# A change to a kernel

A Trainium2 kernel in raw Bass. Each change is traced through the code before it is run; then its result is given, and at the end why.

## The inputs

From the reference program:

~~~python
D_MODEL = 1024
BATCH = 1
SEQ = 512
DEPTH = 2
CHUNK = 64
HEAD_DIM = 64
ROT_DIM = HEAD_DIM // 4
ROPE_THETA = 500000.0
N_HEADS_A = 6
N_HEADS_B = 5
N_HEADS_C = 5
WIDTH_A = N_HEADS_A * HEAD_DIM
WIDTH_B = N_HEADS_B * HEAD_DIM
WIDTH_C = N_HEADS_C * HEAD_DIM
MIX_WIDTH = WIDTH_A + WIDTH_B + WIDTH_C
IDX_HEADS = 8
IDX_DIM = 64
TOPK_MAX = 256
PREV_CHUNKS = 8
BAND = (PREV_CHUNKS + 1) * CHUNK
REL_CLIP = 128
Q_BLOCK = 128
N_BRANCH = 3
FFN_HIDDEN = -(-8 * D_MODEL // (3 * 256)) * 256
RMS_EPS = 1e-6
FORGET_BIAS_LO = 2.0
FORGET_BIAS_HI = 6.0
SPLIT_SIZES = (WIDTH_A, WIDTH_A, WIDTH_A, IDX_HEADS * IDX_DIM, IDX_DIM, IDX_HEADS,
               3 * WIDTH_B, 3 * WIDTH_C, N_HEADS_C, N_BRANCH * D_MODEL)
IN_WIDTH = sum(SPLIT_SIZES)
CTX_LEN = 256
GRID_W = 64
POOL_WIDTH = 512
POOL_WINDOWS = (2, 4, 8, 16)
POOL_GROUPS = len(POOL_WINDOWS)
POOL_GC = POOL_WIDTH // POOL_GROUPS
N_HEADS = 4
V_DIM = 2 * HEAD_DIM
QK_WIDTH = N_HEADS * 2 * HEAD_DIM
ROPE_BASE = 10000.0
def setup_inputs(seed=0):
    out = dict(first_inputs(seed))
    for name, value in second_inputs(seed + 1).items():
        if name != "x":
            out[name + "_2"] = value
    return out
def setup_inputs(seed=0):
    import zlib
    import numpy as np
    out = dict(_drawn_inputs(seed))
    spreads = {}
    factors = {'ada_b': 3.679,
     'norm1_g': 4.099,
     'rel_bias': 3.373,
     'g_mix_2': 7.047,
     'g_mlp_2': 3.836,
     'lam_q2_2': 5.216,
     'g_subln_2': 8.0}
    for name, (base, spread) in spreads.items():
        noise = np.random.default_rng([zlib.crc32(name.encode()), seed]).standard_normal(out[name].shape)
        drawn = base * np.exp(spread * noise) if base else spread * noise
        out[name] = __import__('jax').numpy.asarray(drawn.astype(out[name].dtype))
    for name, factor in factors.items():
        out[name] = (out[name] * factor).astype(out[name].dtype)
    return out
~~~

## The kernel

This version passes the check below. Parts that the changes do not touch are left out, as marked.

~~~python
from contextlib import ExitStack
import numpy as np
import concourse.bass as bass
from concourse import mybir
from concourse.alu_op_type import AluOpType as ALU
F32 = mybir.dt.float32
F32R = mybir.dt.float32r
BF16 = mybir.dt.bfloat16
I32 = mybir.dt.int32
ACT = mybir.ActivationFunctionType
AX = mybir.AxisListType
P = 128
D = 1024
KT = D // P
T = 512
TT = T // P
TC = 256
TA = TC + T
HD = 64
# ... lines 20 to 24 left out
HA, HB, HC, HI = 6, 5, 5, 8
# ... lines 26 to 46 left out
DEPTH = 2
# ... lines 48 to 60 left out
CHUNKS1 = ((0, 8), (8, 8), (16, 6))
# ... lines 62 to 66 left out
    def up(self, *key):
        self.value += self.step
        self.counts[key] = self.value
        return self.sem, self.step
    def note(self, *key):
        self.counts[key] = self.value
    def at(self, *key):
        return self.sem, self.counts.get(key, self.step)
class Map:
    def __init__(self, nc, at):
        self.nc, self.at = nc, at
    def take(self, name, shape, dt=F32):
        size = int(np.prod(shape[1:])) * (2 if dt == BF16 else 4)
        t = self.nc.alloc_sbuf_tensor_at(name, shape, dt, offset=self.at)
        self.at += -(-size // 32) * 32
        return t
# ... lines 83 to 92 left out
    for L in range(DEPTH):
# ... lines 94 to 134 left out
    def matrix(key, w, c0, cols, kt=KT, r0=0):
# ... lines 136 to 162 left out
        for t0, nt in CHUNKS1:
# ... lines 164 to 173 left out
    for L in range(DEPTH):
# ... lines 175 to 203 left out
def program(nc, counts, a):
# ... lines 205 to 208 left out
    top = Map(nc, SBUF0)
    X = top.take("x", [P, KT, TA])
    raw = top.take("raw_weights", [P, RAW, SLOT])
    whi = top.take("weights_hi", [P, 2, SLOT], F32R)
    wlo = top.take("weights_lo", [P, 2, SLOT], F32R)
    cst = top.take("constants", [P, 6, P])
    ident, perm, meanm, dup, dupperm, sel = (cst[:, n, :] for n in range(6))
    identb = top.take("identity_bf16", [P, P], BF16)
    causal = top.take("causal_bf16", [P, P], BF16)
    eps = top.take("eps", [P, 1])
    cond = top.take("cond", [P, KT, 32])
    cond_in = top.take("cond_in", [P, 3, KT])
    cond_sigmoid = top.take("cond_sigmoid", [P, 3, KT])
    mod = top.take("mod", [P, 48, 3])
    ada_bias = top.take("ada_bias", [P, 2 * DEPTH, 48])
# ... lines 224 to 229 stand in the diff
    ropec = one.take("rope_cos", [P, T])
    ropes = one.take("rope_sin", [P, T])
    pcol = one.take("layer_columns", [P, 2 * KT + len(TILES) + 3 * KT])
    wicol = one.take("index_weights", [P, TT, HI])
    stat = one.take("softmax_stats", [P, 4, 4])
# ... lines 235 to 241 stand in the diff
    angle = tmp1.take("angle", [P, T])
    turns = tmp1.take("turns", [P, T])
    mix = Map(nc, one.at)
    oh = mix.take("o_hi", [P, 9, T], F32R)
    ol = mix.take("o_lo", [P, 9, T], F32R)
    att = Map(nc, mix.at)
# ... lines 248 to 254 left out
    gat = Map(nc, mix.at)
    yh = gat.take("y_hi", [P, KT, T], F32R)
    yl = gat.take("y_lo", [P, KT, T], F32R)
    work_out = Map(nc, gat.at).take("squares_out", [P, 3, T])
    gate = gat.take("gates", [P, 6, T])
    ffn = Map(nc, one.at)
# ... lines 261 to 263 left out
    work1 = ffn.take("squares", [P, 3, T])
    two = Map(nc, top.at)
    gh = two.take("h2_hi", [P, KT, TA], F32R)
    gl = two.take("h2_lo", [P, KT, TA], F32R)
    cos2 = two.take("axial_cos", [P, T])
# ... lines 269 to 275 stand in the diff
    gf2 = two.take("norm_g2", [P, KT])
    att2 = Map(nc, two.at)
    q_t = att2.take("q2", [P, NH2, TA])
    k_t = att2.take("k2", [P, NH2, TA])
# ... lines 280 to 284 left out
    window = att2.take("windows", [P, 2, UPAD])
    w_pool = ada_rows[:].rearrange("p a n -> p (a n)").rearrange("p (g d) -> p g d", g=4)
    ffn2 = Map(nc, two.at)
    uh2 = ffn2.take("hidden2_hi", [P, 8, TA], F32R)
# ... lines 289 to 294 stand in the diff
    bg = pcol[:, 2 * KT + len(TILES):]
    z, F = (frow[0:HC, n, :] for n in range(2))
# ... lines 297 to 299 left out
    for n, (key, kt, cols, pieces) in enumerate(order):
# ... lines 301 to 303 left out
    loaded = {n: signal(f"loaded_{n}", 16) for n in
              ("cond", "const", "causal", "ada_bias", "pos", "rope", "x", "ctx", "negsel", "cols", "diagonals", "g1",
               "axial", "cols2", "pool", "g2")}
# ... lines 307 to 310 left out
    meaned, swapped, scored, turned = (signal(n) for n in ("squares_summed", "swapped", "scored", "turned"))
    weighted, aside = signal("values_weighted"), signal("aside_done")
    moved, squared, rooted, h_hi = (signal(n) for n in ("moved_out", "squared", "rooted", "h_rounded"))
    ada_moved, probs, probt_out, biased = (signal(n) for n in ("ada_row_out", "probabilities", "prob_t_out", "bias_made"))
    o_hi, hid_hi, act_misc = signal("o_rounded"), signal("hidden_rounded"), signal("act_aside")
    paired, inverted, scaled, h_lo = (signal(n) for n in ("squares_paired", "inverted", "scaled", "h_split"))
    mod_done, roped, indexed, found = (signal(n) for n in ("mod_done", "roped", "indexed", "found"))
    masked, maxed, normed, o_lo = (signal(n) for n in ("masked", "maxed", "normed", "o_split"))
    hid_lo, summed, dve_misc = signal("hidden_split"), signal("residual_added"), signal("dve_aside")
    rope_a, rope_b, gated = signal("rope_product_a"), signal("rope_product_b"), signal("gated")
    def part_of(work, n, x0, x1):
        at = 0 if work.shape[-1] == TA else TC
        return work[:, n, x0 - at:x1 - at]
    def sync_engine():
        for n, (key, kt, cols, pieces) in enumerate(order):
# ... lines 326 to 336 left out
        for k in range(KT):
            sync.wait_ge(*summed.at("final", k))
            sync.dma_start(out[k], X[:, k, TC:TA]).then_inc(*stored.up(k))
# ... lines 340 to 342 left out
        for n, (key, kt, cols, pieces) in enumerate(order):
# ... lines 344 to 357 left out
    def tensor_engine():
        free = [dve_misc.at("init")] * 8
# ... lines 360 to 395 left out
        def product(out, stationary, moving, first, last, shared=False):
# ... lines 397 to 405 left out
        pending, second_half = {}, {}
        def linear(key, w, c, h, cuts, banks, rows=None, k0=0):
# ... lines 408 to 438 left out
        def norm(segs, work, which, l):
            for s, (x0, x1, h0, m) in enumerate(segs):
                bk, n = 7 - s, x1 - x0
                tensor.wait_ge(*free[bk])
                tensor.wait_ge(*paired.at(which, l, s, KT - 2))
                tensor.matmul(bank[bk][:, 0:n], meanm, part_of(work, 0, x0, x1), start=True, stop=False)
            for s, (x0, x1, h0, m) in enumerate(segs):
                bk, n = 7 - s, x1 - x0
                tensor.wait_ge(*squared.at(which, l, s, KT - 1))
                tensor.matmul(bank[bk][:, 0:n], meanm, part_of(work, 1, x0, x1), start=False,
                              stop=True).then_inc(*meaned.up(which, l, s))
                free[bk] = scaled.at(which, l, s, KT - 1)
            if which in ("norm1", "norm2"):
                finish(ada_steps(which, l))
            if which not in ("final1", "final"):
                for k in range(KT):
# ... lines 455 to 460 stand in the diff
            tensor.matmul(bank[bk][:, 0:n], matrix, x, start=True, stop=True).then_inc(*swapped.up(*key))
            free[bk] = rope_a.at(*key)
# ... lines 463 to 630 left out
        def residual(key, l, h, segs, ready, i0=0):
            cuts = [(h0, h0 + x1 - x0) for x0, x1, m, h0 in segs]
            for i in range(i0, 4):
                w = split_slab((l, *key, i))
                if i == i0:
                    pending.update(ready)
                for c in range(2):
                    n = 2 * i + c
                    banks = [n % 4] if len(segs) == 1 else [2 * (n % 3), 2 * (n % 3) + 1]
                    linear((l, *key, n), w, c * P, h, cuts, banks)
                    for s, bk in enumerate(banks):
                        free[bk] = summed.at(l, *key, n, s)
                tile.note("slab", l, *key, i)
        def feed(l):
            trickle = ada_steps("feed", l) if l == DEPTH - 1 else iter(())
            for t0, nt in CHUNKS1:
                for t in range(t0, t0 + nt):
# ... lines 648 to 652 left out
                        linear((l, "ffn", t, 0), w, 0, (hh, hl), [(0, T)], [2 * q])
                        linear((l, "ffn", t, 1), w, P, (hh, hl), [(0, T)], [2 * q + 1])
                    free[2 * q], free[2 * q + 1] = dve_misc.at(l, "silu", t), hid_lo.at(l, t)
# ... lines 656 to 661 stand in the diff
            norm([(TC, TA, 0, 0)], work1, "norm1", l)
            index(l)
            for kind in KINDS:
# ... lines 665 to 667 left out
            residual(("out",), l, (yh, yl), [(TC, TA, 0, 0)], {k: [o_lo.at(l, "y", k)] for k in range(KT)})
            norm([(TC, TA, 0, 0)], work_out, "norm2", l)
            feed(l)
        def attend2(L, last, segs, value_tile, swap2):
# ... lines 672 to 772 left out
                        ins.then_inc(*tile.up(L, "out2", n))
# ... lines 774 to 777 left out
            def extra(n):
                nonlocal ring
                late = []
                for kind, m in TILES2[n]:
# ... lines 782 to 802 left out
                    else:
# ... lines 804 to 808 left out
                        for c0, c1 in (TOK, CTX) if kind == "k" else reversed(segs):
                            bk, seg = 3 + ring % 3, "tok" if c0 else "ctx"
                            ring += 1
                            tensor.wait_ge(*free[bk])
                            for k in range(KT):
# ... lines 814 to 819 left out
                                if k == KT - 1:
                                    ins.then_inc(*tile.up(L, "in2", part, m, seg))
# ... lines 822 to 849 left out
        def second_layer(L):
# ... lines 851 to 863 left out
                        yield
            def swap2(part, n, bk):
# ... lines 866 to 872 stand in the diff
            tile.note("slab", L, "qk", 0)
            tensor.wait_ge(*loaded["axial"].at())
# ... lines 875 to 884 left out
            outs = [(TC, TA, 1, TC)] if last else [(TC, TA, 1, TC), (0, TC, 2, 0)]
            residual(("out2",), L, (gh, gl), outs, {}, 2)
            norm([(TC, TA, TC, 1)] if last else [(TC, TA, TC, 1), (0, TC, 0, 2)], work2, "in2", L)
            for chunk in range(DFF // D):
# ... lines 889 to 909 left out
                residual(("down2", chunk), L, (uh2, ul2), outs,
                         {n: [hid_lo.at(L, "2", chunk, n)] for n in range(KT)})
        tensor.wait_ge(*dve_misc.at("cond"))
# ... lines 913 to 919 stand in the diff
    def units2(last):
        units = []
# ... lines 922 to 926 left out
    def scalar_engine():
        scalar.dma_start(cst[:], a["consts"]).then_inc(*loaded["const"].up())
        for m, name in enumerate(("c_cols", "c2_cols", "cctx_cols")):
            scalar.dma_start(cond_in[:, m, :], a[name]).then_inc(*loaded["cond"].up())
        scalar.dma_start(cm[:], a["causal"]).then_inc(*loaded["causal"].up())
        scalar.dma_start(negsel[0:HC], a["negsel"]).then_inc(*loaded["negsel"].up())
        scalar.dma_start(pos[:], a["positions"].to_broadcast((P, T))).then_inc(*loaded["pos"].up())
        scalar.wait_ge(*dve_misc.at("init"))
        scalar.dma_start(small[:, 0, 0:2], a["rope_cols"]).then_inc(*loaded["rope"].up())
        scalar.dma_start(ada_bias[:], a["ada_b_cols"].rearrange("l p n -> p l n")).then_inc(*loaded["ada_bias"].up())
        scalar.dma_start(X[:, :, TC:TA], a["x_t"].rearrange("(k p) t -> p k t", p=P)).then_inc(*loaded["x"].up())
        scalar.dma_start(X[:, :, 0:TC], a["ctx_t"].rearrange("(k p) t -> p k t", p=P)).then_inc(*loaded["ctx"].up())
# ... lines 939 to 954 left out
        def square(k, segs, work, which, l, ready):
            for s, (x0, x1, h0, m) in enumerate(segs):
# ... lines 957 to 971 stand in the diff
            for k in range(KT):
                for s, (x0, x1, h0, m) in enumerate(segs):
                    scalar.wait_ge(*scaled.at(which, l, s, k))
                    scalar.activation(hi[:, k, h0:h0 + x1 - x0], bank[4 + n % 2][:, 0:x1 - x0], ACT.Identity,
                                      bias=col[:, 1, k, m:m + 1]).then_inc(*h_hi.up(which, l, s, k))
                    n += 1
        def index(l):
            qi = [val[:].rearrange("p n c -> p (n c)")[:, T * n:T * n + T] for n in range(3)] + [frow[:, 0, :]]
            relu, ki = soft[:, 3:5, :], soft[:, 7, :]
            scalar.wait_ge(*h_lo.at("norm1", l, 0, KT - 1))
            for n in range(4):
                scalar.wait_ge(*tile.at(l, "qi", n))
                scalar.activation(qi[n], bank[n][:, :], ACT.Identity,
                                  bias=bt[:, TQI + n:TQI + n + 1]).then_inc(*moved.up(l, "qi", n))
            scalar.wait_ge(*tile.at(l, "ki"))
            scalar.activation(ki, bank[4][:, :], ACT.Identity, bias=bt[:, TKI:TKI + 1]).then_inc(*moved.up(l, "ki"))
# ... lines 988 to 996 left out
        def project(l, kind):
# ... lines 998 to 1010 left out
            for which in "vqk":
                for c in range(3):
# ... lines 1013 to 1015 left out
                    if which == "v":
                        if c == 2:
                            scalar.wait_ge(*turned.at(l, kind, "v", 0))
                        dst, bias, scale = soft[:, 3 + c % 2, :], bt[:, TV0 + 3 * kn + c:TV0 + 3 * kn + c + 1], 1.0
                    elif which == "q":
                        dst, bias, scale = qk[:, c, :], bq[:, kn, c:c + 1], HD ** -0.5
                    else:
                        t0 = TILE0[kind] + 3 + c
                        dst, bias, scale = qk[:, 3 + c, :], bt[:, t0:t0 + 1], 1.0
                    scalar.activation(dst, bank[bk][:, :], ACT.Identity, bias=bias,
                                      scale=scale).then_inc(*moved.up(l, kind, which, c))
# ... lines 1027 to 1030 left out
                if (kind, which) == ("C", "v"):
                    scalar.wait_ge(*tile.at(l, "f"))
                    scalar.activation(z, bank[4][0:HC, :], ACT.Identity,
                                      bias=bt[0:HC, TF:TF + 1]).then_inc(*moved.up(l, "f"))
# ... lines 1035 to 1043 left out
        def attend(l, kind):
            heads = HEADS[kind]
            units = [(h, i) for h in range(heads) for i in range(TT)]
            def bias(u):
# ... lines 1048 to 1056 left out
                scalar.activation(biast[:, q, 0:w], bank[6 + h % 2][:, 0:w], ACT.Identity,
                                  bias=fcol[:, i, h:h + 1]).then_inc(*biased.up(l, u))
            def exponential(u):
                w, q, bk = (units[u][1] + 1) * P, u % 2, u % 2
                nm, rs = stat[:, u % 4, 0:1], stat[:, u % 4, 1:2]
                src, scale = (bank[bk][:, 0:w], 1.0) if kind == "A" else (logit[:, q, 0:w], -1.0)
# ... lines 1063 to 1100 left out
        def diagonals(l, h):
# ... lines 1102 to 1104 left out
            scalar.dma_start(relt[:], src).then_inc(*loaded["diagonals"].up(l, h))
        def branches(l):
            scalar.wait_ge(*weighted.at(l, "C", HC * TT - 1))
            for jj in range(KT // 2):
                for br in range(3):
                    for q in range(2):
# ... lines 1111 to 1114 left out
                        scalar.activation(gate[:, g, :], bank[q][:, :], ACT.Sigmoid,
                                          bias=bg[:, br * KT + jj * 2 + q:br * KT + jj * 2 + q + 1]).then_inc(
# ... lines 1117 to 1120 left out
        def feed(l):
            trickle = ada_steps("feed", l) if l == DEPTH - 1 else iter(())
            for t0, nt in CHUNKS1:
                for t in range(t0, t0 + nt):
# ... lines 1125 to 1130 left out
                    else:
                        scalar.wait_ge(*h_lo.at("norm2", l, 0, KT - 1))
                    scalar.activation(sg[:, q, :], bank[2 * q][:, :], ACT.Sigmoid).then_inc(*act_misc.up(l, "sig", t))
                    scalar.wait_ge(*dve_misc.at(l, "glu", t))
# ... lines 1135 to 1140 stand in the diff
            scalar.wait_ge(*dve_misc.at(l, "bq"))
            index(l)
            for kind in KINDS:
# ... lines 1144 to 1146 left out
            for n in range(KT):
                square(n, seg, work_out, "norm2", l, [summed.at(l, "out", n, 0)])
            norm(seg, "norm2", l, hh)
# ... lines 1150 to 1159 stand in the diff
            scalar.dma_start(pcol2[:], a["cols2"][L]).then_inc(*loaded["cols2"].up(L, 0))
            scalar.dma_start(lamr, a["lam"][L:L + 1].to_broadcast((P, 4, HD))).then_inc(*loaded["cols2"].up(L))
        def lambdas(L):
            scalar.wait_ge(*dve_misc.at(L, "lam"))
            scalar.activation(lams[:, 2:4], lams[:, 0:2], ACT.Exp).then_inc(*act_misc.up(L, "lam"))
        def second_layer(L):
            last = L == DEPTH - 1
            segs = [TOK] if last else [CTX, TOK]
# ... lines 1168 to 1173 stand in the diff
            scalar.dma_start(w_pool, a["w_pool_2"][L].rearrange("g c d -> c g d")).then_inc(*loaded["pool"].up(L))
            def move_tile(part, n, places):
                scalar.wait_ge(*tile.at(L, "in2", part, n))
                for (c0, c1), (bk, at) in zip([CTX, TOK] if part == 2 else segs, places):
# ... lines 1178 to 1181 left out
                    else:
                        ins = scalar.activation((q_t, k_t)[part - 1][:, n, c0:c1], src, ACT.Copy,
                                                scale=HD ** -0.5 if part == 1 else 1.0)
                ins.then_inc(*moved.up(L, "in2", part, n))
                moved.note(L, "in2", part, n, "tok")
            def move_segment(part, n, c0, c1, bk):
                seg, src = "tok" if c0 else "ctx", bank[bk][:, 0:c1 - c0]
                scalar.wait_ge(*tile.at(L, "in2", part, n, seg))
# ... lines 1190 to 1192 left out
                else:
                    ins = scalar.activation((q_t, k_t)[part - 1][:, n, c0:c1], src, ACT.Copy,
                                            scale=HD ** -0.5 if part == 1 else 1.0)
                ins.then_inc(*moved.up(L, "in2", part, n, seg))
# ... lines 1197 to 1210 left out
            if not last:
                scalar.wait_ge(*dve_misc.at("scales", "in2", L, 2))
# ... lines 1213 to 1243 left out
        def attend2(L, last, segs, move_segment, move_values):
# ... lines 1245 to 1280 left out
            def head_norm(n):
                for s, (c0, c1) in reversed(list(enumerate(segs))):
                    scalar.wait_ge(*meaned.at(L, "head", n, s))
                    scalar.activation(k_t[:, n, c0:c1], bank[6][:, 0:c1 - c0], ACT.Sqrt, bias=eps[:, 0:1],
                                      scale=float(D // P)).then_inc(*rooted.up(L, "head", n, s))
# ... lines 1286 to 1289 left out
            def pool_out(g):
                nonlocal ring
                for s, (c0, c1) in enumerate(segs):
# ... lines 1293 to 1295 left out
                    ins = scalar.activation(u_t[:, g, o + c0:o + c1], bank[bk][:, 0:c1 - c0], ACT.Copy,
                                            scale=pcol2[:, 2 * KT + g:2 * KT + g + 1])
                ins.then_inc(*moved.up(L, "pool", g))
            def pool_last(s):
                if s < len(segs):
# ... lines 1301 to 1303 left out
                    scalar.activation(u_t[:, 0, o + c0:o + c1], bank[6][:, 0:c1 - c0], ACT.Copy,
                                      scale=pcol2[:, 2 * KT:2 * KT + 1]).then_inc(*moved.up(L, "pool", 0, s))
# ... lines 1306 to 1365 left out
        scalar.wait_ge(*loaded["cond"].at())
        scalar.activation(cond_sigmoid[:], cond_in[:], ACT.Sigmoid).then_inc(*act_misc.up("cond"))
# ... lines 1368 to 1370 left out
        scalar.activation(ropes[:], ropes[:], ACT.Sin).then_inc(*act_misc.up("sines"))
        layer_columns(0)
        for n in range(KT):
            square(n, [(TC, TA, 0, 0)], work1, "norm1", 0, [loaded["x"].at()])
# ... lines 1375 to 1389 stand in the diff
    def vector_engine():
        for r in range(RAW):
            vector.memset(raw[:, r, :], 0.0).then_inc(*dve_misc.up("raw", r))
        vector.wait_ge(*loaded["const"].at())
        vector.tensor_copy(identb[:], ident)
        vector.wait_ge(*loaded["causal"].at())
        vector.tensor_copy(causal[:], cm[:])
        vector.memset(eps[:], EPS)
        vector.memset(small[:], 0.0).then_inc(*dve_misc.up("init"))
        vector.memset(cond[:], 0.0).then_inc(*dve_misc.up("cond0"))
        vector.wait_ge(*act_misc.at("cond"))
# ... lines 1401 to 1421 left out
        def norm_scales(g, sc, sh, m, key):
            vector.scalar_tensor_tensor(out=col[:, 0, :, m], in0=mod[:, sc * 8:sc * 8 + 8, m], scalar=1.0, in1=g,
                                        op0=ALU.add, op1=ALU.mult)
            vector.tensor_copy(col[:, 1, :, m], mod[:, sh * 8:sh * 8 + 8, m]).then_inc(*dve_misc.up("scales", *key, m))
        def add_square(k, segs, work, which, l):
            for s, (x0, x1, h0, m) in enumerate(segs):
                total = part_of(work, 0, x0, x1)
                if 1 <= k < KT - 1:
                    vector.wait_ge(*squared.at(which, l, s, k))
                    if k > 1:
                        vector.wait_ge(*paired.at(which, l, s, k - 1))
                    vector.tensor_tensor(total, total, part_of(work, 1 + (k + 1) % 2, x0, x1),
                                         ALU.add).then_inc(*paired.up(which, l, s, k))
        def invert(segs, which, l):
            for s, (x0, x1, h0, m) in enumerate(segs):
                rstd = bank[7 - s][:, 0:x1 - x0]
# ... lines 1438 to 1445 stand in the diff
            steps = [(k, s) for k in range(KT) for s in range(len(segs))]
            def scale(n):
                k, s = steps[n]
                x0, x1, h0, m = segs[s]
                if n >= 2:
                    vector.wait_ge(*h_lo.at(which, l, steps[n - 2][1], steps[n - 2][0]))
                vector.scalar_tensor_tensor(out=bank[4 + n % 2][:, 0:x1 - x0], in0=X[:, k, x0:x1],
                                            scalar=col[:, 0, k, m:m + 1], in1=bank[7 - s][:, 0:x1 - x0], op0=ALU.mult,
                                            op1=ALU.mult).then_inc(*scaled.up(which, l, s, k))
            def low(n):
                k, s = steps[n]
                x0, x1, h0, m = segs[s]
                vector.wait_ge(*scaled.at(which, l, s, k))
                vector.wait_ge(*h_hi.at(which, l, s, k))
                vector.scalar_tensor_tensor(out=lo[:, k, h0:h0 + x1 - x0], in0=bank[4 + n % 2][:, 0:x1 - x0],
                                            scalar=col[:, 1, k, m:m + 1], in1=hi[:, k, h0:h0 + x1 - x0].bitcast(F32),
                                            op0=ALU.add, op1=ALU.subtract).then_inc(*h_lo.up(which, l, s, k))
            for n in range(len(steps) + 1):
                if n < len(steps):
                    scale(n)
                if n:
                    low(n - 1)
            if which in ("norm1", "norm2"):
                ada_finish(which, l)
        def angles():
            vector.wait_ge(*loaded["rope"].at())
            vector.wait_ge(*loaded["pos"].at())
# ... lines 1473 to 1498 left out
        def rope(x, n, cos, sin, tmp, bk, key, ready, before=None):
# ... lines 1500 to 1517 left out
        def index(l):
            work, relu, tmp, ki = soft[:, 0:3, :], soft[:, 3:5, :], soft[:, 5, :], soft[:, 7, :]
# ... lines 1520 to 1592 left out
        def attend(l, kind):
            heads = HEADS[kind]
            units = [(h, i) for h in range(heads) for i in range(TT)]
            def prepare(h):
                bias = biast[:, h % 2, :]
# ... lines 1598 to 1620 left out
            def normalise(u):
# ... lines 1622 to 1624 left out
                vector.reciprocal(rr, rs).then_inc(*inverted.up(l, kind, u))
                vector.wait_ge(*inverted.at(l, kind, u))
# ... lines 1627 to 1648 left out
        def branches(l):
            vector.wait_ge(*weighted.at(l, "C", HC * TT - 1))
            for jj in range(KT // 2):
                for q in range(2):
# ... lines 1653 to 1659 left out
                    vector.tensor_tensor(x[0], x[0], gate[:, 2 + q, :], ALU.add).then_inc(*gated.up(l, jj, q, "sum"))
                    vector.wait_ge(*gated.at(l, jj, q, "sum"))
                    vector.tensor_tensor(x[0], x[0], gate[:, 4 + q, :], ALU.add).then_inc(*gated.up(l, jj, q))
                    n = 2 * jj + q
                    vector.wait_ge(*o_hi.at(l, "y", n))
# ... lines 1665 to 1671 stand in the diff
                    bk, at = n % 4 if len(segs) == 1 else 2 * (n % 3) + s, 0
                    if key == ("out2",) and n < 4:
                        bk, at = out2_place(n, x0)
                    xs = X[:, n, x0:x1]
# ... lines 1676 to 1683 stand in the diff
                    q = t % 2
                    vector.wait_ge(*act_misc.at(l, "sig", t))
                    vector.tensor_tensor(sg[:, q, :], bank[2 * q][:, :], sg[:, q, :],
# ... lines 1687 to 1690 left out
                                         ALU.mult).then_inc(*dve_misc.up(l, "glu", t))
                    vector.wait_ge(*hid_hi.at(l, t))
# ... lines 1693 to 1705 stand in the diff
            vector.wait_ge(*mod_done.at(*(("norm2", l - 1) if l else ("start", None))))
            norm_scales(pcol[:, 0:KT], 1, 0, 0, ("norm1", l))
# ... lines 1708 to 1710 left out
        def first_layer(l):
            seg = [(TC, TA, 0, 0)]
            vector.wait_ge(*dve_misc.at(l, "bq"))
            norm(seg, "norm1", l, hh, hl)
            index(l)
            for kind in KINDS:
                project(l, kind)
                attend(l, kind)
# ... lines 1719 to 1731 stand in the diff
                ins.then_inc(*summed.up(which, k))
                scaled.note(which, None, 0, k)
        def lambdas(L):
            lam0 = 0.8 - 0.6 * float(np.exp(-0.3 * L))
            vector.wait_ge(*loaded["cols2"].at(L))
            for n in range(2):
                vector.tensor_tensor(lamr[:, 2 * n, :], lamr[:, 2 * n, :], lamr[:, 2 * n + 1, :],
                                     ALU.mult).then_inc(*dve_misc.up(L, "lam_product", n))
                vector.wait_ge(*dve_misc.at(L, "lam_product", n))
                vector.tensor_reduce(lams[:, n:n + 1], lamr[:, 2 * n, :], AX.X, ALU.add).then_inc(*dve_misc.up(L, "lam"))
            vector.wait_ge(*act_misc.at(L, "lam"))
            vector.tensor_tensor(lams[:, 4:5], lams[:, 2:3], lams[:, 3:4],
                                 ALU.subtract).then_inc(*dve_misc.up(L, "lam_difference"))
            vector.wait_ge(*dve_misc.at(L, "lam_difference"))
            vector.tensor_scalar(lams[:, 5:6], lams[:, 4:5], lam0, -1.0, ALU.add, ALU.mult)
            vector.tensor_scalar(lams[:, 6:7], pcol2[:, 2 * KT + 4:2 * KT + 5], 1.0 - lam0, None,
                                 ALU.mult).then_inc(*dve_misc.up(L, "lam_columns"))
        def second_scales(L):
# ... lines 1750 to 1761 stand in the diff
            rope2(L, 2, 0, 3)
            attend2(L, last, segs)
            outs = [(TC, TA, 1, TC)] if last else [(TC, TA, 1, TC), (0, TC, 2, 0)]
# ... lines 1765 to 1771 stand in the diff
                lambdas(L + 1)
            count = 0
            for chunk in range(DFF // D):
                for n in range(KT):
                    for s, (c0, c1) in enumerate(segs):
                        x = bank[n % 4 if last else 2 * (n % 3) + s][:, 0:c1 - c0]
                        vector.wait_ge(*moved.at(L, "relu2", chunk, n, s))
                        vector.tensor_tensor(x, x, sq2[:, count % 2, 0:c1 - c0],
                                             ALU.mult).then_inc(*dve_misc.up(L, "square", count))
                        count += 1
                    for s, (c0, c1) in enumerate(segs):
                        x = bank[n % 4 if last else 2 * (n % 3) + s][:, 0:c1 - c0]
                        vector.wait_ge(*hid_hi.at(L, "2", chunk, n, s))
                        vector.wait_ge(*dve_misc.at(L, "square", count - len(segs) + s))
# ... lines 1786 to 1797 stand in the diff
                residual(("down2", chunk), L, 5, outs, then)
        def centred_mean(L, g, segs):
# ... lines 1800 to 1805 left out
            vector.tensor_tensor(s_a[:, 1:UPAD], u[:, 0:UPAD - 1], u[:, 1:UPAD],
                                 ALU.add).then_inc(*dve_misc.up(L, "window", g, 1))
# ... lines 1808 to 1810 left out
            while 2 * step < win:
                vector.wait_ge(*dve_misc.at(L, "window", g, step))
                lo, hi_ = lo + step, hi_ - step
                vector.tensor_tensor(nxt[:, lo:hi_], cur[:, lo - step:hi_ - step], cur[:, lo + step:hi_ + step],
                                     ALU.add).then_inc(*dve_misc.up(L, "window", g, 2 * step))
# ... lines 1816 to 1819 left out
            for c0, c1 in segs:
                o = PAD if c0 == 0 else 3 * PAD
                x0, x1 = o + c0, o + c1
# ... lines 1823 to 1826 left out
            for c0, c1 in segs:
                o = PAD if c0 == 0 else 3 * PAD
                x0, x1 = o + c0, o + c1
# ... lines 1830 to 1833 left out
        def attend2(L, last, segs):
# ... lines 1835 to 1838 left out
            def maximum(u):
                n, t, nk, _ = units[u]
                vector.wait_ge(*scored.at(L, "2", u))
                vector.tensor_reduce(
                    stat2[:, u % 4, 0:2],
                    psum[:, 0:2 * max(nk, 512)].rearrange("p (m k) -> p m k", m=2)[:, :, 0:nk],
                    AX.X, ALU.max, negate=True).then_inc(*maxed.up(L, "2", u))
            def combine(u):
# ... lines 1847 to 1850 left out
                vector.reciprocal(rr, rs).then_inc(*inverted.up(L, "2", u))
# ... lines 1852 to 1937 left out
        vector.wait_ge(*loaded["ada_bias"].at())
        ada_finish("start")
        vector.wait_ge(*act_misc.at("sines"))
        vector.tensor_scalar(ropes[:], ropes[:], small[:, 0, 1:2], None, ALU.mult).then_inc(*dve_misc.up("sines"))
        vector.wait_ge(*dve_misc.at("sines"))
        first_scales(0)
        for n in range(KT):
# ... lines 1945 to 1955 stand in the diff
        scale_tokens("final", gf2)
    sync_engine()
# ... lines 1958 to 2046 left out
~~~

## The check

Each version is built for the chip and then run in the instruction-level simulator with its race detector on. The run must end, and the outputs must be finite and agree with the reference within bounds. A version can fail by a data race, a semaphore race, a deadlock, NaN or inf, wrong values, a read of memory that it has not written, or a refusal by the build. The simulator fills memory that was never written with NaN and refuses most reads of bytes that still belong to an earlier tile. The race detector takes semaphore waits and drains, with what follows from them, as order. Queue order serves between TensorE's matmuls and transposes, except in the row-tile case below; on another engine it does not order a compute instruction's write after an earlier compute instruction's read, whatever the distance. It also counts as data races, when nothing orders them, two engines on one PSUM bank and 32-partition quadrant, reads included; two matmuls from different row tiles of one tiling mode into one bank and quadrant; and two Pool instructions in which different Q7 cores both read or both write the same 16 partitions, the cores being counted from each operand's start partition. A wait on an engine's compute instruction covers its earlier compute instructions. Most reads of SBUF or PSUM bytes last written under another tensor's name are refused, padding included.

## Change 1, to the kernel above

~~~diff
--- before.py
+++ after.py
@@ -224,6 +224,8 @@
     ada_rows = top.take("ada_rows", [P, 2, 256])
     col = top.take("norm_columns", [P, 2, KT, 3])
     small = top.take("small", [P, 16, 4])
+    gf1 = top.take("norm_g1", [P, KT])
+    pcol2 = top.take("layer_columns_2", [P, 2 * KT + 4 + 1])
     one = Map(nc, top.at)
     hh = one.take("h_hi", [P, KT, T], F32R)
     hl = one.take("h_lo", [P, KT, T], F32R)
@@ -235,7 +237,6 @@
     negsel = one.take("minus_row_select", [P, HC, P])
     fcol = one.take("forget_columns", [P, TT, HC])
     bq = one.take("scaled_query_bias", [P, 3, 3])
-    gf1 = one.take("norm_g1", [P, KT])
     tmp1 = Map(nc, one.at)
     cm = tmp1.take("causal_f32", [P, P])
     pos = tmp1.take("pos_int", [P, T], I32)
@@ -269,7 +270,6 @@
     sin2 = two.take("axial_sin", [P, T])
     perm2 = perm
     edge = two.take("edge_factors", [P, 4, 16])
-    pcol2 = two.take("layer_columns_2", [P, 2 * KT + 4 + 1])
     lamr = cst[:, 3:5, :].rearrange("p a (b d) -> p (a b) d", d=HD)
     lams = two.take("lambda_columns", [P, 8])
     stat2 = two.take("softmax_stats_2", [P, 4, 8])
@@ -289,6 +289,7 @@
     ul2 = ffn2.take("hidden2_lo", [P, 8, TA], F32R)
     work2 = Map(nc, ffn2.at).take("squares_2", [P, 3, TA])
     sq2 = ffn2.take("relu_squared", [P, 4, T])
+    log1, inverse1 = sq2[:, 0, :], sq2[:, 1, :]
     psum = scope.enter_context(nc.psum_tensor("psum", [P, 8 * 512], F32))
     bank = [psum[:, 512 * n:512 * n + 512] for n in range(8)]
     bt = pcol[:, 2 * KT:2 * KT + len(TILES)]
@@ -455,6 +456,21 @@
                     pending[k] = [h_lo.at(which, l, s, k) for s in range(len(segs))]
                 u = [(k, s) for k in range(KT) for s in range(len(segs))]
                 free[4], free[5] = h_lo.at(which, l, u[-2][1], u[-2][0]), h_lo.at(which, l, u[-1][1], u[-1][0])
+        def sums(which, l, s, n, bk, work, x0, x1):
+            tensor.wait_ge(*free[bk])
+            tensor.wait_ge(*paired.at(which, l, s, KT - 2))
+            tensor.matmul(bank[bk][:, 0:n], meanm, part_of(work, 0, x0, x1), start=True, stop=False)
+            tensor.wait_ge(*squared.at(which, l, s, KT - 1))
+            tensor.matmul(bank[bk][:, 0:n], meanm, part_of(work, 1, x0, x1), start=False,
+                          stop=True).then_inc(*meaned.up(which, l, s))
+        def enter(segs):
+            sums("final1", None, 0, T, 2, work1, TC, TA)
+            sums("in1", 0, 0, T, 7, work2, TC, TA)
+            free[6] = h_lo.at("in1", 0, 1, KT - 1)
+            for k in range(KT):
+                pending[k] = [h_lo.at("in1", 0, s, k) for s in range(2)]
+            free[4], free[5] = h_lo.at("in1", 0, 0, KT - 1), h_lo.at("in1", 0, 1, KT - 1)
+            free[2], free[7] = dve_misc.at("log12"), dve_misc.at("tokens", KT - 1)
         def swap(x, n, bk, key, matrix, ready):
             tensor.wait_ge(*ready)
             tensor.wait_ge(*free[bk])
@@ -656,6 +672,8 @@
                     tile.note("slab", l, "ffn", t)
                     if t >= 2:
                         next(trickle, None)
+                if l == DEPTH - 1 and t0 == CHUNKS1[-1][0]:
+                    sums("ctx1", 0, 0, TC, 6, work2, 0, TC)
                 residual(("down", t0), l, (uh, ul), [(TC, TA, 0, 0)],
                          {k: [hid_lo.at(l, t0 + k)] for k in range(nt)})
         def first_layer(l):
@@ -866,7 +884,11 @@
                 swap((q_t, k_t)[part - 1][:, n, TC:TA], T, bk, (L, "2", part, n), perm2,
                      moved.at(L, "in2", part, n, "tok"))
                 free[bk] = roped.at(L, "2", part, n)
-            norm([(TC, TA, TC, 1), (0, TC, 0, 2)], work2, "in1", L)
+            both = [(TC, TA, TC, 1), (0, TC, 0, 2)]
+            if L:
+                norm(both, work2, "in1", L)
+            else:
+                enter(both)
             segs = [TOK] if last else [CTX, TOK]
             w = split_slab((L, "qk", 0))
             wide([(L, "in2", 1, 0), (L, "in2", 2, 0)], w, (gh, gl), [segs, [CTX, TOK]], [1, 2, 3] if last else [0, 1, 2, 3])
@@ -913,7 +935,6 @@
         finish(ada_steps("start"))
         for l in range(DEPTH):
             first_layer(l)
-        norm([(TC, TA, 0, 0)], work1, "final1", None)
         for L in range(DEPTH):
             second_layer(L)
         norm([(TC, TA, TC, 1)], work2, "final", None)
@@ -957,15 +978,28 @@
                 scalar.wait_ge(*ready[s])
                 if k >= 3:
                     scalar.wait_ge(*paired.at(which, l, s, k - 2))
+                scale = gf1[:, k:k + 1] if (which, l, s) == ("in1", 0, 0) else 1.0
                 scalar.activation(part_of(work, 1 + (k + 1) % 2 if k else 0, x0, x1), X[:, k, x0:x1],
-                                  ACT.Square).then_inc(*squared.up(which, l, s, k))
+                                  ACT.Square, scale=scale).then_inc(*squared.up(which, l, s, k))
         def root(segs, which, l):
             for s, (x0, x1, h0, m) in enumerate(segs):
                 mean = bank[7 - s][:, 0:x1 - x0]
                 scalar.wait_ge(*meaned.at(which, l, s))
                 scalar.activation(mean, mean, ACT.Sqrt, bias=eps[:, 0:1]).then_inc(*rooted.up(which, l, s))
+        def enter_root():
+            scalar.wait_ge(*meaned.at("final1", None, 0))
+            scalar.activation(log1, bank[2][:, :], ACT.Ln, bias=eps[:, 0:1]).then_inc(*act_misc.up("log1"))
+            scalar.wait_ge(*act_misc.at("log1"))
+            scalar.activation(inverse1, log1, ACT.Exp, scale=-1.0).then_inc(*act_misc.up("inverse1"))
+            scalar.wait_ge(*dve_misc.at("mean2"))
+            scalar.activation(bank[7][:, :], bank[7][:, :], ACT.Ln, bias=eps[:, 0:1]).then_inc(*act_misc.up("log2"))
+            scalar.wait_ge(*dve_misc.at("log12"))
+            scalar.activation(bank[7][:, :], bank[7][:, :], ACT.Exp, scale=-0.5).then_inc(*rooted.up("in1", 0, 0))
         def norm(segs, which, l, hi):
-            root(segs, which, l)
+            if (which, l) == ("in1", 0):
+                enter_root()
+            else:
+                root(segs, which, l)
             if which in ("norm1", "norm2"):
                 finish(ada_steps(which, l))
             n = 0
@@ -1135,6 +1169,11 @@
                     if t == t0 and t0:
                         scalar.wait_ge(*tile.at(l, "down", CHUNKS1[CHUNKS1.index((t0, nt)) - 1][0], KT - 1))
                     scalar.copy(uh[:, t - t0, :], bank[2 * q + 1][:, :]).then_inc(*hid_hi.up(l, t))
+                if l == DEPTH - 1 and t0 == CHUNKS1[1][0]:
+                    lambdas(0)
+                    scalar.wait_ge(*loaded["g1"].at())
+                    for n in range(KT):
+                        square(n, [(0, TC, 0, 2)], work2, "ctx1", 0, [loaded["ctx"].at()])
         def first_layer(l):
             seg = [(TC, TA, 0, 0)]
             norm(seg, "norm1", l, hh)
@@ -1150,10 +1189,18 @@
             if l < DEPTH - 1:
                 scalar.wait_ge(*dve_misc.at("scales", "norm2", l, 0))
                 layer_columns(l + 1)
+            else:
+                layer_columns2(0)
             feed(l)
+            if l == DEPTH - 1:
+                scalar.wait_ge(*meaned.at("ctx1", 0, 0))
+                scalar.activation(bank[6][:, 0:TC], bank[6][:, 0:TC], ACT.Sqrt,
+                                  bias=eps[:, 0:1]).then_inc(*rooted.up("in1", 0, 1))
             for n in range(KT):
                 key = ("norm1", l + 1) if l < DEPTH - 1 else ("final1", None)
                 square(n, seg, work1, *key, [summed.at(l, "down", CHUNKS1[-1][0], n, 0)])
+                if l == DEPTH - 1:
+                    square(n, seg, work2, "in1", 0, [summed.at(l, "down", CHUNKS1[-1][0], n, 0)])
         def layer_columns(l):
             scalar.dma_start(pcol[:], a["cols1"][l]).then_inc(*loaded["cols"].up(l))
         def layer_columns2(L):
@@ -1168,6 +1215,9 @@
             both = [(TC, TA, TC, 1), (0, TC, 0, 2)]
             outs = both[:1] if last else both
             norm(both, "in1", L, gh)
+            if L == 0:
+                scalar.wait_ge(*scaled.at("in1", 0, 0, KT - 1))
+                scalar.activation(bank[7][:, :], log1, ACT.Exp, scale=-0.5).then_inc(*act_misc.up("rstd1"))
             last_group = ADA["up2", L - 1] if L else ADA["feed", DEPTH - 1]
             scalar.wait_ge(*ada_col.at(*last_group[-1]))
             scalar.wait_ge(*ada_col.at(*last_group[-2]))
@@ -1375,15 +1425,9 @@
         scalar.dma_start(gf1[:], a["final1_cols"]).then_inc(*loaded["g1"].up())
         for l in range(DEPTH):
             first_layer(l)
-        root([(TC, TA, 0, 0)], "final1", None)
-        scalar.wait_ge(*loaded["ctx"].at())
-        for n in range(KT):
-            square(n, [(TC, TA, TC, 1), (0, TC, 0, 2)], work2, "in1", 0, [summed.at("final1", n), loaded["ctx"].at()])
         for dst, name in ((cos2, "cos2"), (sin2, "sin2"), (perm2, "perm2"), (edge, "edge")):
             scalar.dma_start(dst[:], a[name]).then_inc(*loaded["axial"].up())
         scalar.dma_start(gf2[:], a["g_final_cols"]).then_inc(*loaded["g2"].up())
-        layer_columns2(0)
-        lambdas(0)
         for L in range(DEPTH):
             second_layer(L)
         root([(TC, TA, TC, 1)], "final", None)
@@ -1438,8 +1482,24 @@
                 vector.wait_ge(*rooted.at(which, l, s))
                 vector.reciprocal(rstd, rstd).then_inc(*inverted.up(which, l, s))
                 vector.wait_ge(*inverted.at(which, l, s))
+        def enter():
+            vector.wait_ge(*meaned.at("in1", 0, 0))
+            vector.wait_ge(*act_misc.at("inverse1"))
+            vector.tensor_tensor(bank[7][:, :], bank[7][:, :], inverse1, ALU.mult).then_inc(*dve_misc.up("mean2"))
+            vector.wait_ge(*act_misc.at("log2"))
+            vector.tensor_tensor(bank[7][:, :], bank[7][:, :], log1, ALU.add).then_inc(*dve_misc.up("log12"))
+            vector.wait_ge(*rooted.at("in1", 0, 0))
+        def leave():
+            vector.wait_ge(*act_misc.at("rstd1"))
+            for k in range(KT):
+                vector.scalar_tensor_tensor(out=X[:, k, TC:TA], in0=X[:, k, TC:TA], scalar=gf1[:, k:k + 1],
+                                            in1=bank[7][:, :], op0=ALU.mult,
+                                            op1=ALU.mult).then_inc(*dve_misc.up("tokens", k))
         def norm(segs, which, l, hi, lo):
-            invert(segs, which, l)
+            if (which, l) == ("in1", 0):
+                enter()
+            else:
+                invert(segs, which, l)
             if which in ("norm1", "norm2"):
                 for slot in ADA[which, l]:
                     vector.wait_ge(*ada_moved.at(*slot))
@@ -1665,7 +1725,7 @@
                     vector.wait_ge(*gated.at(l, jj, q))
                     vector.tensor_tensor(yl[:, n, :], x[0], yh[:, n, :].bitcast(F32),
                                          ALU.subtract).then_inc(*o_lo.up(l, "y", n))
-        def residual(key, l, part, segs, then=None):
+        def residual(key, l, part, segs, then=()):
             for n in range(KT):
                 vector.wait_ge(*tile.at(l, *key, n | 1 if key == ("out2",) and n < 4 else n))
                 for s, (x0, x1, m, _) in enumerate(segs):
@@ -1676,8 +1736,8 @@
                     vector.scalar_tensor_tensor(out=xs, in0=bank[bk][:, at:at + x1 - x0],
                                                 scalar=mod[:, part * 8 + n, m:m + 1], in1=xs, op0=ALU.mult,
                                                 op1=ALU.add).then_inc(*summed.up(l, *key, n, s))
-                if then:
-                    add_square(n, segs, *then)
+                for sums in then:
+                    add_square(n, *sums)
         def feed(l):
             for t0, nt in CHUNKS1:
                 for t in range(t0, t0 + nt):
@@ -1693,13 +1753,22 @@
                     vector.wait_ge(*dve_misc.at(l, "glu", t))
                     vector.tensor_tensor(ul[:, t - t0, :], bank[2 * q + 1][:, :], uh[:, t - t0, :].bitcast(F32),
                                          ALU.subtract).then_inc(*hid_lo.up(l, t))
+                then = []
                 if t0 == CHUNKS1[1][0] and l == DEPTH - 1:
                     ada_finish("feed", l)
-                then = None
+                    lambdas(0)
+                    second_scales(0)
+                    then = [([(0, TC, 0, 2)], work2, "ctx1", 0)]
                 if t0 == CHUNKS1[-1][0]:
-                    then = (work1, "norm1", l + 1) if l < DEPTH - 1 else (work1, "final1", None)
+                    seg = [(TC, TA, 0, 0)]
                     if l < DEPTH - 1:
+                        then = [(seg, work1, "norm1", l + 1)]
                         first_scales(l + 1)
+                    else:
+                        then = [(seg, work1, "final1", None), (seg, work2, "in1", 0)]
+                        vector.wait_ge(*rooted.at("in1", 0, 1))
+                        vector.reciprocal(bank[6][:, 0:TC], bank[6][:, 0:TC]).then_inc(*inverted.up("in1", 0, 1))
+                        vector.wait_ge(*inverted.at("in1", 0, 1))
                 residual(("down", t0), l, 5, [(TC, TA, 0, 0)], then)
         def first_scales(l):
             vector.wait_ge(*loaded["cols"].at(l))
@@ -1719,13 +1788,13 @@
             branches(l)
             vector.wait_ge(*mod_done.at("B", l))
             norm_scales(pcol[:, KT:2 * KT], 4, 3, 0, ("norm2", l))
-            residual(("out",), l, 2, seg, (work_out, "norm2", l))
+            residual(("out",), l, 2, seg, [(seg, work_out, "norm2", l)])
             vector.wait_ge(*dve_misc.at("scales", "norm2", l, 0))
             norm(seg, "norm2", l, hh, hl)
             feed(l)
         def scale_tokens(which, gf):
             invert([(TC, TA, 0, 0)], which, None)
-            vector.wait_ge(*loaded["g1" if which == "final1" else "g2"].at())
+            vector.wait_ge(*loaded["g2"].at())
             for k in range(KT):
                 ins = vector.scalar_tensor_tensor(out=X[:, k, TC:TA], in0=X[:, k, TC:TA], scalar=gf[:, k:k + 1],
                                                   in1=bank[7][:, :], op0=ALU.mult, op1=ALU.mult)
@@ -1750,12 +1819,18 @@
             vector.wait_ge(*mod_done.at(*(("up2", L - 1) if L else ("norm2", DEPTH - 1))))
             for m in (1, 2):
                 norm_scales(pcol2[:, 0:KT], 1, 0, m, ("in1", L))
+            if L == 0:
+                vector.wait_ge(*dve_misc.at("scales", "in1", 0, 2))
+                vector.wait_ge(*loaded["g1"].at())
+                vector.tensor_tensor(col[:, 0, :, 1], col[:, 0, :, 1], gf1[:], ALU.mult).then_inc(*dve_misc.up("scales_g1"))
         def second_layer(L):
             last = L == DEPTH - 1
             segs = [TOK] if last else [CTX, TOK]
             both = [(TC, TA, TC, 1), (0, TC, 0, 2)]
-            vector.wait_ge(*dve_misc.at("scales", "in1", L, 2))
+            vector.wait_ge(*dve_misc.at("scales", "in1", L, 2) if L else dve_misc.at("scales_g1"))
             norm(both, "in1", L, gh, gl)
+            if L == 0:
+                leave()
             vector.wait_ge(*h_lo.at("in1", L, 1, KT - 1))
             vector.memset(u_t[:], 0.0).then_inc(*dve_misc.up(L, "zero"))
             rope2(L, 1, 0, 1)
@@ -1765,7 +1840,7 @@
             vector.wait_ge(*mod_done.at(*(("up2", L - 1) if L else ("feed", DEPTH - 1))))
             for m in (1, 2):
                 norm_scales(pcol2[:, KT:2 * KT], 4, 3, m, ("in2", L))
-            residual(("out2",), L, 2, outs, (work2, "in2", L))
+            residual(("out2",), L, 2, outs, [(outs, work2, "in2", L)])
             vector.wait_ge(*dve_misc.at("scales", "in2", L, 2))
             norm(both[:1] if last else both, "in2", L, gh, gl)
             if not last:
@@ -1786,12 +1861,12 @@
                         vector.tensor_tensor(ul2[:, n, c0:c1], x, uh2[:, n, c0:c1].bitcast(F32),
                                              ALU.subtract).then_inc(*hid_lo.up(L, "2", chunk, n, s))
                     hid_lo.note(L, "2", chunk, n)
-                then = None
+                then = []
                 if chunk == 0:
                     ada_finish("gm", L)
                     vector.wait_ge(*mod_done.at("gm", L))
                 if chunk == DFF // D - 1:
-                    then = (work2, "final", None) if last else (work2, "in1", L + 1)
+                    then = [(outs, work2, "final", None) if last else (outs, work2, "in1", L + 1)]
                     if not last:
                         ada_finish("up2", L)
                         second_scales(L + 1)
@@ -1945,11 +2020,6 @@
             add_square(n, [(TC, TA, 0, 0)], work1, "norm1", 0)
         for l in range(DEPTH):
             first_layer(l)
-        scale_tokens("final1", gf1)
-        for n in range(KT):
-            add_square(n, [(TC, TA, TC, 1), (0, TC, 0, 2)], work2, "in1", 0)
-        lambdas(0)
-        second_scales(0)
         vector.wait_ge(*loaded["axial"].at())
         for L in range(DEPTH):
             second_layer(L)
~~~

### Trace

1. Hunks in order.
- `gf1`, `pcol2` move from the `one`/`two` maps to `top`; both maps shift together.
- `log1`, `inverse1` name `sq2[:, 0, :]`, `sq2[:, 1, :]`.
- Tensor: `sums` and `enter` are added (banks 2, 6, 7, work1, work2); "ctx1" sums go before the last `down`; `enter` replaces `norm` for "in1" at L=0; the "final1" norm is removed.
- Scalar: `square` gains a scale; `enter_root` is added; in the last `feed`, `lambdas(0)` and the context squares come after chunk 1; `layer_columns2(0)` precedes that `feed`; the Sqrt on bank 6 and the "in1" squares follow it; `rstd1` is added; the old entry block goes.
- Vector: `enter`, `leave` are added; `residual` takes a list; in chunk 1 of the last `feed`, `lambdas(0)` and `second_scales(0)` run; the bank 6 reciprocal is in chunk 2; `scales_g1` is added; the old block goes.

2. `gf1` and `pcol2` in `top`. Each is written by a scalar DMA under its own name, with waits on `loaded["g1"]` and `loaded["cols2"]`. `top` space belongs to no phase map, so loading `pcol2` during the first layers overwrites nothing. Both maps start at `top.at`, so growth is about 64 bytes at most; no space sum is needed.

3. What else does the earlier `layer_columns2(0)` write? `lamr` is `cst[:, 3:5, :]`, that is `dup` and `dupperm`. The DMA follows the scalar norm of "norm2" for l=1. That wait chain goes through `h_lo`/`scaled` of norm2, which comes after the tensor work of `index` and the attention of that layer in queue order. The sites that read `dup` are left out; nothing printed uses them in `feed`. `meanm` (2) and `sel` (5) are untouched.

4. `lambdas(0)` writes `lams`. Where is `lams`, and what lives there during `feed` of l=1? `lams = two.take("lambda_columns", [P, 8])`. Offsets from `top.at` in `two`: `gh` is 8*768*4 = 24576 bytes, and `gl` ends at 49152. `cos2` ends at 51200, `sin2` at 53248, `edge` (4*16*4 = 256) at 53504. `perm2` and `lamr` are views, and `pcol2` has left. So `lams` is at 53504..53536.

5. The `one` map at the same base: `hh`, `hl` end at 32768; `ropec`, `ropes` at 36864; `pcol` takes (16 + len(TILES) + 24)*4, a few hundred bytes; `wicol` 128; `stat` 64; `negsel` 5*128*4 = 2560; `fcol` 80, padded to 96; `bq` 36, padded to 64. `one.at` is near 40100, depending on len(TILES). `ffn = Map(nc, one.at)` takes its hidden buffers there. Lines 261 to 263 are left out, but `uh`, `ul` and `sg` must be those before `work1`. `uh` and `ul` are indexed by `t - t0` up to 7 over T columns, hence at least 8*2048 = 16384 bytes each.

6. `lams` lies about 13400 bytes past `one.at`. If `uh` or `ul` comes first, that is tile 6 of it (6*2048 = 12288). If a two-slot `sg` of 4096 bytes comes first, it is tile 4. Either way `lams` sits inside a hidden tile, and chunk 1 (`(8, 8)`) fills all eight tiles.

7. Is that tile dead when `lams` is written? Vector at t0 = 8 has run t = 8..15, each ending in `hid_lo.up(l, t)`. Then come `ada_finish("feed", l)` and `lambdas(0)`, whose `vector.tensor_reduce(lams[:, n:n + 1], ...)` writes 53504 onwards. Only after that does `residual(("down", t0), ...)` run on Vector. Tensor's `residual(("down", 8))` has `(uh, ul)` as moving operands, and each of 8 output tiles n contracts over all k = 0..7. Its data waits are `hid_lo.at(l, t0 + k)`, all met before `lambdas` begins.

8. Is there any wait between them? Vector waits in `lambdas` on `loaded["cols2"]`, `lam_product`, `act_misc.at(L, "lam")` and `lam_difference`; none is a tensor "down" signal. `ada_finish` is left out, but its ada work cannot cover tensor's later down tiles: banks are `n % 4`, and `free[bk] = summed.at(l, *key, n, s)`. Down tile n = 4 therefore needs Vector's `summed` for n = 0, issued after `lambdas`. So tiles n = 0..3 read the hidden slot with nothing ordering them against the `lams` write, and tiles n = 4..7 surely read it after the write.

9. By time: `hid_lo` of t = 14 lets k = 6 of n = 0 start, then t = 15 the rest, while Vector still does `ada_finish` and two small product-and-reduce pairs with waits. Tensor is then streaming n = 0 onward. The write by Vector and scalar's Exp into `lams[:, 2:4]` land among unordered matmul reads. On later reads the bytes were last written as `lambda_columns`, which is also refused, and the products would be wrong.

10. The remaining places. Is `work2` safe in the first-layer feed? `uh2`, `ul2` follow `two`'s end near 53.7 KB, so `work2` starts near 102.9 KB, above `work1`, which ends near 83 KB. It overlaps `yl` and `work_out`, whose matmuls finished before norm2 and the feed, and `gate` and `soft`, last used before the feed too. The context squares therefore do not collide.

11. `log1`, `inverse1`: `work2 = Map(nc, ffn2.at).take(...)` does not advance `ffn2`, so `sq2` begins at the same byte. `log1` is bytes 0..2048 of it, `inverse1` 2048..4096. "in1" totals for tokens are `work2[:, 0, 256:768]`, bytes 1024..3072. Tensor issues `sums("final1", ...)`, then `sums("in1", ...)`, which reads those bytes. Scalar waits only for `meaned.at("final1", None, 0)` before writing `log1`. That signal comes from the matmul before the "in1" matmuls, so it does not cover them: a second unordered write against a read.

12. Legality of new operands: `enter`'s Vector ops take one PSUM input and one SBUF input, and `leave` likewise, which satisfies the Trainium skill's PSUM rule of at most one tensor input from PSUM. The bank 6 chain goes meaned, Sqrt, `rooted`, reciprocal, each by a wait. The removed "final1" block takes its `summed.at("final1", ...)` users with it.

13. Weighing: two unordered overlaps. The first met is `lams` over a live hidden tile in chunk 1 of layer 1; the second is `log1` over the "in1" sums. The race holds on any schedule, because no wait relates the `lams` write to down tiles 0..3. The forecast is a data race, with a refused read as the nearest alternative.

Verdict before the run: it fails with a data race (chance of passing: 3 in 100).

### Result

The version failed with a data race.

~~~text
RaceCondition: Single-core race (core 0)
WRITE(lambda_columns_102) without proper synchronization with prior op READ(hidden_hi_93) which is PE instruction #7859, but this WRITE is only synchronized with PE instructions through #7840.
Prior Instruction I-12489 :  PE Matmult wait:S[hidden_split]>=37 out=[dt.float32@psum_set:[[4096, 128], [1, 512]]] in=[dt.float32r@hidden_hi_93_set+3072:[[4096, 128], [1, 512]], dt.float32r@weights_hi_51_set+1536:[[4096, 128], [1, 128]]] start_tensor_calc=False stop_tensor_calc=False tile_size=(128, 128) tile_position=(0, 0) 
Current Instruction I-28142 : DVE TensorReduce wait:S[dve_aside]>=147 out=[dt.float32@lambda_columns_102_set:[[8, 128], [1, 1]]] in=[dt.float32@constants_53_set+384:[[768, 128], [1, 64]]] op=AluOpType.add axis=AxisListType.X  update:S[dve_aside]++1
~~~

## Trying a fix

Step 8 found it: the first `TensorReduce` writes `lambda_columns_102`, ordered through PE #7840, while #7859 reads `hidden_hi_93` at +3072, step 6's tile 6. `lams` needs bytes outside both phase maps. Step 11's `log1` overlap is mended too, by waiting for the "in1" sums.

~~~diff
--- before.py
+++ after.py
@@ -227,4 +227,5 @@
     gf1 = top.take("norm_g1", [P, KT])
     pcol2 = top.take("layer_columns_2", [P, 2 * KT + 4 + 1])
+    lams = top.take("lambda_columns", [P, 8])
     one = Map(nc, top.at)
     hh = one.take("h_hi", [P, KT, T], F32R)
@@ -272,5 +273,4 @@
     edge = two.take("edge_factors", [P, 4, 16])
     lamr = cst[:, 3:5, :].rearrange("p a (b d) -> p (a b) d", d=HD)
-    lams = two.take("lambda_columns", [P, 8])
     stat2 = two.take("softmax_stats_2", [P, 4, 8])
     gf2 = two.take("norm_g2", [P, KT])
@@ -988,5 +988,5 @@
                 scalar.activation(mean, mean, ACT.Sqrt, bias=eps[:, 0:1]).then_inc(*rooted.up(which, l, s))
         def enter_root():
-            scalar.wait_ge(*meaned.at("final1", None, 0))
+            scalar.wait_ge(*meaned.at("in1", 0, 0))
             scalar.activation(log1, bank[2][:, :], ACT.Ln, bias=eps[:, 0:1]).then_inc(*act_misc.up("log1"))
             scalar.wait_ge(*act_misc.at("log1"))
~~~

In `top`, `lams` shares no bytes with `uh`. The later `meaned` count covers the "final1" sums and both "in1" matmuls, so `log1` and `inverse1` land after the last read of `work2`. The base rises by 32 bytes: `two` keeps its end, `one` grows by 32. No wait closes a cycle, since those sums need no entry result. A left-out reader of `dup`, a left-out use of bank 6 or the space limit could still fail it; passing is likelier. Chance of passing: 77 in 100.

The patched version passed the check.

The run confirms the patched version in the simulator; it was not run on a chip. Taking `lams` from `top` cures the fault for 32 bytes and adds no wait. The changed `meaned` wait, which no run tested alone, gives up the overlap of the first `Ln` with the "in1" sums. Another place to mend is `log1` and `inverse1` themselves: bytes apart from `work2` would keep that overlap.

## Why change 1 failed

Outside TensorE's own queue, a compute instruction's write must be ordered after earlier compute instructions' reads of the same bytes by waits or drains, or by what follows from them, whatever tensor the bytes were read under; the check states the rule, and the message shows the break. Before the change, `lambdas(0)` followed `scale_tokens("final1", gf1)`, whose `rooted` wait rests on `meaned`, behind all down matmuls. A chip would be harmed too: engines run in parallel and synchronise only through semaphores, as the Trainium skill's page "Trainium Architecture — The Big Picture" states, and down tiles 4 to 7 would read overwritten hidden values (not run).

The trace in hindsight. The forecast was right, by the real cause. Steps 4 to 8 decided it. Step 2 has a false number, "growth is about 64 bytes at most"; `pcol2` takes 84 bytes padded to 96, so the end of the `one` map rises by 96 and that of `two` by 32. The message settles step 6's doubt: `uh` comes first. Step 10 puts the matmuls of `work_out` before norm2; they are norm2's own sums, which still end before the feed. Steps 3, 5, 6, 7, 8 and 10 rested partly on left-out lines (`dup` readers, `ffn` order and sizes, the waits in `linear`, `ada_finish`). Step 11's second fault follows from the code: `log1` shares `work2` bytes 1024 to 2048, while Scalar waited only on "final1". No run reported it; the patched version waits on "in1" there.

To carry over. When a computation is moved earlier into another phase, add up the address of every buffer it writes against the map live in that phase, and find the wait or drain that orders each write after the last read there.
